# A change to a kernel

A Trainium2 kernel in Tile. Each change is traced through the code before it is run; then its result is given, and at the end why.

## The inputs

From the reference program:

~~~python
D_MODEL = 2048
BATCH = 1
SEQ = 512
DEPTH = 1
ROPE_THETA = 500000.0
EPS = 1e-6
A_GROUPS = 8
A_GROUP_DIM = 128
A_WIDTH = A_GROUPS * A_GROUP_DIM
CHUNK = 128
B_HEADS = 8
B_KV_HEADS = 2
B_HEAD_DIM = 128
B_WIDTH = B_HEADS * B_HEAD_DIM
IDX_HEADS = 16
IDX_DIM = 64
TOPK_MAX = 256
Q_BLOCK = 128
M_HEADS = 4
M_HEAD_DIM = 256
M_WIDTH = M_HEADS * M_HEAD_DIM
MEM_LEN = 256
SPLIT_SIZES = (
    A_WIDTH, A_WIDTH, A_WIDTH,
    B_WIDTH, B_KV_HEADS * B_HEAD_DIM, B_KV_HEADS * B_HEAD_DIM,
    B_WIDTH,
    IDX_HEADS * IDX_DIM, IDX_DIM, IDX_HEADS,
    M_WIDTH, M_WIDTH,
    D_MODEL, D_MODEL, D_MODEL,
)
D_IN = sum(SPLIT_SIZES)
SPLIT_OFFSETS = tuple(int(o) for o in np.cumsum(SPLIT_SIZES)[:-1])
kernel_name = 'hybrid_gmlp_dsa_memxattn_gated_block'
_first_inputs = setup_inputs
_narrow_inputs = setup_inputs
~~~

The reference program's inputs, by name, type and shape:

~~~text
x: float32 [1, 512, 2048]
mem: float32 [1, 256, 2048]
positions: int32 [1, 512]
norm_gain: float32 [1, 2048]
w_in: float32 [1, 2048, 14928]
gmlp_ln_gain: float32 [1, 1024]
gmlp_ln_bias: float32 [1, 1024]
spatial_w: float32 [1, 8, 128, 128]
spatial_b: float32 [1, 8, 128]
w_branch_a: float32 [1, 1024, 2048]
q_norm_gain: float32 [1, 128]
k_norm_gain: float32 [1, 128]
idx_k_ln_gain: float32 [1, 64]
idx_k_ln_bias: float32 [1, 64]
w_branch_b: float32 [1, 1024, 2048]
mem_norm_gain: float32 [1, 2048]
w_mem_kv: float32 [1, 2048, 2048]
mem_q_norm_gain: float32 [1, 256]
mem_k_norm_gain: float32 [1, 256]
w_branch_m: float32 [1, 1024, 2048]
w_out: float32 [1, 2048, 2048]
~~~

## The kernel

This version passes the check below.

~~~python
from collections import deque
from contextlib import ExitStack
import concourse.bass as bass
import concourse.tile as tile
from concourse import mybir
from concourse.masks import make_identity
from concourse._compat import with_exitstack
F32 = mybir.dt.float32
F32R = mybir.dt.float32r
BF16 = mybir.dt.bfloat16
I32 = mybir.dt.int32
AF = mybir.ActivationFunctionType
OP = mybir.AluOpType
AX = mybir.AxisListType
P = 128
D = 2048
T = 512
NT = T // P
KT = D // P
MEM = 256
EPS = 1e-6
TOPK = 128
FILL = -3.0e38
NEG = -1.0e30
O_AU, O_AV, O_AZ = 0, 1024, 2048
O_BQ, O_BK = 3072, 4096
O_BZ = 4608
O_IQ, O_IK = 5632, 6656
O_MQ, O_MZ = 6736, 7760
O_GA, O_GB, O_GM = 8784, 10832, 12880
D_IN = 14928
INV_FREQ = [
    1.0, 0.44036659598350525, 0.1939227432012558, 0.08539710193872452,
    0.03760603070259094, 0.016560440883040428, 0.007292664609849453, 0.0032114461064338684,
    0.0014142135623842478, 0.0006227724370546639, 0.00027424818836152554, 0.00012076973507646471,
    5.3182957344688475e-05, 2.34199997066753e-05, 1.0313385246263351e-05, 4.541670477919979e-06,
]
@with_exitstack
def hybrid_block(ctx: ExitStack, tc: tile.TileContext, a, out):
    nc = tc.nc
    V, S, G, PE, SP = nc.vector, nc.scalar, nc.gpsimd, nc.tensor, nc.sync
    pool = lambda name, bufs, **k: ctx.enter_context(tc.tile_pool(name=name, bufs=bufs, **k))
    const = pool("const", 1)
    hpool = pool("hpool", 1)
    ypool = pool("ypool", 1)
    wpool = pool("wpool", 3)
    big = pool("big", 7)
    mid = pool("mid", 4)
    tiny = pool("tiny", 4)
    ps_acc = pool("ps_acc", 4, space=bass.MemoryType.PSUM)
    ps_aux = pool("ps_aux", 4, space=bass.MemoryType.PSUM)
    dram = pool("dram", 1, space=bass.MemoryType.DRAM)
    def big8(shape, dt=F32):
        return big.tile(shape, dt, tag="b8", name="b8", padded_shape=[P, 2048] if len(shape) == 2 else None)
    def mid2(shape, dt=F32):
        return mid.tile(shape, dt, tag="s2", name="s2")
    def acc_bank():
        return ps_acc.tile([P, 512], F32, tag="acc", name="acc")
    def aux_bank():
        return ps_aux.tile([P, 512], F32, tag="aux", name="aux")
    tasks = deque()
    def submit(gen):
        tasks.append(gen)
        return gen
    credit = [0]
    def pump(budget):
        credit[0] += budget
        while credit[0] > 0 and tasks:
            try:
                credit[0] -= next(tasks[0])
            except StopIteration:
                tasks.popleft()
        if not tasks:
            credit[0] = 0
    def finish(gen):
        while gen in tasks:
            credit[0] = 0
            pump(1)
    ident = const.tile([P, P], F32, name="ident")
    make_identity(nc, ident)
    def row_bcast(name, src, n, eng=G):
        t = const.tile([P, n], F32, name=name)
        eng.dma_start(t, src.partition_broadcast(P) if src.ndim == 1 else src.to_broadcast([P, n]))
        return t
    CK = 2
    def split(hi, lo, src):
        S.copy(hi, src)
        V.tensor_tensor(lo, src, hi.bitcast(F32), op=OP.subtract)
    def chunks(w, c0, width, ktiles, with_load=None):
        wv = w.rearrange("(k p) c -> p k c", p=P)
        for k0 in range(0, ktiles, CK):
            raw = wpool.tile([P, CK, 512], F32, tag="raw", name="raw")
            if with_load:
                with_load(k0)
            for kk in range(CK) if with_load and k0 == 0 else (slice(0, CK),):
                k = k0 + kk if kk in range(CK) else slice(k0, k0 + CK)
                SP.dma_start(raw[:, kk, :width], wv[:, k, c0:c0 + width])
            for kk in range(CK):
                hi = wpool.tile([P, 512], F32R, tag="whi", name="whi", bufs=4)
                lo = wpool.tile([P, 512], F32R, tag="wlo", name="wlo", bufs=4)
                split(hi[:, :width], lo[:, :width], raw[:, kk, :width])
                yield k0 + kk, hi, lo
    def three(ps, lh, ll, rh, rl, first, last):
        PE.matmul(ps, lhsT=lh, rhs=rh, start=first, stop=False)
        PE.matmul(ps, lhsT=lh, rhs=rl, start=False, stop=False)
        PE.matmul(ps, lhsT=ll, rhs=rh, start=False, stop=last)
    def token_major(w, c0, act, ktiles, toks, width=512, budget=1900, make=None, with_load=None):
        ah, al = act
        ps = [acc_bank() for _ in toks]
        for k, hi, lo in chunks(w, c0, width, ktiles, with_load):
            if make:
                make(k)
            for i, t in enumerate(toks):
                ts = slice(t * P, (t + 1) * P)
                three(ps[i][:, :width], ah[:, k, ts], al[:, k, ts], hi[:, :width], lo[:, :width],
                      k == 0, k == ktiles - 1)
            pump(budget)
        return ps
    def feature_major(w, c0, act, ktiles, width=512, budget=1900):
        ah, al = act
        fs = [(f, min(P, width - f)) for f in range(0, width, P)]
        ps = [acc_bank() for _ in fs]
        for k, hi, lo in chunks(w, c0, width, ktiles):
            for i, (f, m) in enumerate(fs):
                PE.matmul(ps[i][:m], lhsT=hi[:, f:f + m], rhs=ah[:, k, :], start=(k == 0), stop=False)
                PE.matmul(ps[i][:m], lhsT=hi[:, f:f + m], rhs=al[:, k, :], start=False, stop=False)
                PE.matmul(ps[i][:m], lhsT=lo[:, f:f + m], rhs=ah[:, k, :], start=False, stop=(k == ktiles - 1))
            pump(budget)
        return ps
    def staggered(items, *stages):
        states = [list(it) for it in items]
        for i in range(len(states) + len(stages) - 1):
            for n in (0, *range(len(stages) - 1, 0, -1)):
                if 0 <= i - n < len(states):
                    yield stages[n](*states[i - n])
    def rstd(sums, n, scale, wide=False):
        if wide:
            t, r, u = mid2([P, n]), mid2([P, n]), mid2([P, n])
        else:
            t, r, u = (tiny.tile([P, n], F32, name=m, bufs=2) for m in ("rs_t", "rs_r", "rs_u"))
        V.tensor_scalar(t, sums, scale, EPS, op0=OP.mult, op1=OP.add)
        S.activation(u, t, AF.Sqrt)
        V.reciprocal(r, u)
        V.tensor_tensor(u, r, r, op=OP.mult)
        V.tensor_tensor(u, u, t, op=OP.mult)
        V.tensor_scalar(u, u, -0.5, 1.5, op0=OP.mult, op1=OP.add)
        V.tensor_tensor(r, r, u, op=OP.mult)
        return r
    mTh = ypool.tile([P, KT, MEM], F32R, tag="yh", name="mTh")
    mTl = ypool.tile([P, KT, MEM], F32R, tag="yl", name="mTl")
    hTh = hpool.tile([P, KT, T], F32R, tag="hh", name="hTh")
    hTl = hpool.tile([P, KT, T], F32R, tag="hl", name="hTl")
    hT = (hTh, hTl)
    w_in = a["w_in"]
    ones = const.tile([P, P], F32, name="ones")
    V.memset(ones, 1.0)
    mem_g = const.tile([P, KT], F32, name="mem_g")
    S.dma_start(mem_g, a["mem_norm_gain"])
    x_g = const.tile([P, KT], F32, name="x_g")
    S.dma_start(x_g, a["norm_gain"])
    score_all = const.tile([P, 9 * P], F32, name="score")
    mem_sq = score_all[:, :MEM]
    G.memset(mem_sq, 0.0)
    mem_raw = [big8([P, KT // 2, MEM]) for _ in range(2)]
    def mem_load(k):
        SP.dma_start(mem_raw[k // 8][:, k % 8:k % 8 + CK, :], a["mem"][:, k:k + CK, :])
    def mem_tile(k):
        m = mem_raw[k // 8][:, k % 8, :]
        S.activation(mTh[:, k, :], m, AF.Copy, scale=mem_g[:, k:k + 1])
        V.scalar_tensor_tensor(mTl[:, k, :], m, mem_g[:, k:k + 1], mTh[:, k, :].bitcast(F32),
                               op0=OP.mult, op1=OP.subtract)
        sq = mid2([P, MEM])
        G.tensor_tensor(sq, m, m, op=OP.mult)
        G.tensor_tensor(mem_sq, mem_sq, sq, op=OP.add)
    x_rb = []
    xs = []
    x_sum = []
    def x_squares():
        xs.extend(big8([P, 4, T]) for _ in range(4))
        acc = mid2([P, T])
        x_sum.append(acc)
        for k in range(KT):
            x = xs[k // 4][:, k % 4, :]
            if k % 2 == 0:
                SP.dma_start(xs[k // 4][:, k % 4:k % 4 + 2, :], a["xT"][:, k:k + 2, :])
            sq = mid2([P, T]) if k else acc
            V.tensor_tensor(sq, x, x, op=OP.mult)
            if k:
                V.tensor_tensor(acc, acc, sq, op=OP.add)
            yield 1200
    def x_scale():
        ss = aux_bank()
        PE.matmul(ss, lhsT=ones, rhs=x_sum[0], start=True, stop=True)
        x_rb.append(rstd(ss, T, 1.0 / D, wide=True))
    def x_tile(k):
        x = xs[k // 4][:, k % 4, :]
        V.scalar_tensor_tensor(x, x, x_g[:, k:k + 1], x_rb[0], op0=OP.mult, op1=OP.mult)
        split(hTh[:, k, :], hTl[:, k, :], x)
    inv = const.tile([P, 16], F32, name="inv")
    cc = const.tile([P, NT, 32], F32, name="cc")
    sn = const.tile([P, NT, 32], F32, name="sn")
    cc8 = const.tile([P, NT, 16], F32, name="cc8")
    sn8 = const.tile([P, NT, 16], F32, name="sn8")
    def rope_tables():
        import numpy as np
        for i, f in enumerate(INV_FREQ):
            G.memset(inv[:, i:i + 1], float(np.float32(f)))
        pos_i = const.tile([P, NT], I32, name="pos_i")
        SP.dma_start(pos_i, a["positions"].rearrange("b (t p) -> p (b t)", p=P), allow_slow_non_contiguous=True)
        pos = const.tile([P, NT], F32, name="pos")
        V.tensor_copy(pos, pos_i)
        ang = const.tile([P, NT, 16], F32, name="ang")
        kq = const.tile([P, NT, 16], F32, name="kq")
        V.tensor_tensor(ang, pos[:, :, None].to_broadcast([P, NT, 16]),
                        inv[:, None, :].to_broadcast([P, NT, 16]), op=OP.mult)
        for s in (20, 10, 0):
            whole = 2 * np.pi * 2.0 ** s
            c1 = np.floor(whole / 2.0 ** (s - 9)) * 2.0 ** (s - 9)
            c2 = np.floor((whole - c1) / 2.0 ** (s - 21)) * 2.0 ** (s - 21)
            c3 = whole - c1 - c2
            V.tensor_scalar(kq, ang, float(np.float32(1.0 / whole)), 12582912.0, op0=OP.mult, op1=OP.add)
            V.tensor_scalar(kq, kq, -12582912.0, None, op0=OP.add)
            for c in (c1, c2, c3):
                V.scalar_tensor_tensor(ang, kq, -float(c), ang, op0=OP.mult, op1=OP.add)
        V.tensor_scalar(ang, ang, 3.1415925, -3.1415925, op0=OP.min, op1=OP.max)
        S.activation(sn[:, :, 16:32], ang, AF.Sin)
        S.activation(kq, ang, AF.Sin, scale=0.5)
        yield 2500
        V.tensor_tensor(kq, kq, kq, op=OP.mult)
        V.tensor_scalar(cc[:, :, 0:16], kq, -2.0, 1.0, op0=OP.mult, op1=OP.add)
        V.tensor_copy(cc[:, :, 16:32], cc[:, :, 0:16])
        V.tensor_scalar(sn[:, :, 0:16], sn[:, :, 16:32], -1.0, None, op0=OP.mult)
        for d8, d in ((cc8, cc), (sn8, sn)):
            V.tensor_copy(d8.rearrange("p t (a i) -> p t a i", a=2),
                          d.rearrange("p t (a i two) -> p t a i two", a=2, two=2)[:, :, :, :, 0])
    def rope(q, c, s, half, toks):
        n, h = q.shape[1], q.shape[2]
        sh = [P, n, h, half]
        tmp = mid2([P, n, h, 2 * half])
        bc = lambda x, lo: x[:, toks, None, lo:lo + half].to_broadcast(sh)
        V.tensor_tensor(tmp[:, :, :, 0:half], q[:, :, :, half:2 * half], bc(s, 0), op=OP.mult)
        V.tensor_tensor(tmp[:, :, :, half:], q[:, :, :, 0:half], bc(s, half), op=OP.mult)
        for o in (0, half):
            V.tensor_tensor(q[:, :, :, o:o + half], q[:, :, :, o:o + half], bc(c, o), op=OP.mult)
        V.tensor_tensor(q[:, :, :, 0:2 * half], q[:, :, :, 0:2 * half], tmp, op=OP.add)
    def head_norm(q, gain):
        n, h, d = q.shape[1:]
        ss = tiny.tile([P, n * h], F32, name="hn_ss")
        for i in range(n):
            sq = mid2([P, h, d])
            S.activation(sq, q[:, i], AF.Square)
            V.tensor_reduce(ss[:, i * h:(i + 1) * h], sq, axis=AX.X, op=OP.add)
            yield 700
        r = rstd(ss, n * h, 1.0 / d)
        yield 800
        for i in range(n):
            V.tensor_tensor(q[:, i], q[:, i], r[:, i * h:(i + 1) * h, None].to_broadcast([P, h, d]), op=OP.mult)
            V.tensor_tensor(q[:, i], q[:, i], gain[:, None, :].to_broadcast([P, h, d]), op=OP.mult)
            yield 1200
    km = big8([P, 2, 1024])
    vm = big8([P, 2, 1024])
    mT = (mTh, mTl)
    w_kv = a["w_mem_kv"]
    mem_r = []
    def mem_scales():
        pt = aux_bank()
        for m in range(2):
            PE.matmul(pt[:, m:m + 1], lhsT=mem_sq[:, m * P:(m + 1) * P], rhs=ones[:, 0:1], start=True, stop=True)
        mem_r.append(rstd(pt[:, 0:2], 2, 1.0 / D))
        yield 500
    def mem_out(cg, ps):
        dst = km if cg < 2 else vm
        for m in range(2):
            S.activation(dst[:, m, (cg % 2) * 512:(cg % 2 + 1) * 512], ps[m], AF.Copy, scale=mem_r[0][:, m:m + 1])
        yield 100
    def late_scale(k):
        if k == 8:
            finish(x_sq)
            x_scale()
    for cg in range(4):
        ps = token_major(w_kv, cg * 512, mT, KT, (0, 1), budget=700, make={0: mem_tile, 3: late_scale}.get(cg),
                         with_load=None if cg else mem_load)
        if cg == 0:
            qg = row_bcast("qg", a["q_norm_gain"], P)
            kg = row_bcast("kg", a["k_norm_gain"], P)
            mqg = row_bcast("mqg", a["mem_q_norm_gain"], 256)
            mkg = row_bcast("mkg", a["mem_k_norm_gain"], 256)
            ikg = row_bcast("ikg", a["idx_k_ln_gain"], 64)
            ikb = row_bcast("ikb", a["idx_k_ln_bias"], 64)
            submit(mem_scales())
            submit(mem_out(cg, ps))
            x_sq = submit(x_squares())
        else:
            for _ in mem_out(cg, ps):
                pass
    kmT = big8([P, 8, MEM])
    def mem_keys():
        q = km.rearrange("p m (h d) -> p m h d", d=256)
        for m in range(2):
            yield from head_norm(q[:, m].rearrange("p (a h) d -> p a h d", a=2), mkg)
        for hd in range(0, 8, 2):
            pt = aux_bank().rearrange("p (a b) -> p a b", b=MEM)
            for j in range(2):
                for m in range(2):
                    PE.transpose(pt[:, j, m * P:(m + 1) * P], km[:, m, (hd + j) * P:(hd + j + 1) * P], ident)
            V.tensor_copy(kmT[:, hd:hd + 2, :], pt)
            yield 700
    ikh = const.tile([P, T], F32R, name="ikh")
    ikl = const.tile([P, T], F32R, name="ikl")
    iw = const.tile([P, NT, 16], F32, name="iw")
    bias_all = const.tile([P, 10 * P], BF16, name="bias")
    SC_AT = (None, 0, 2 * P, 5 * P)
    def packed(t, b, lead=0):
        o = 0 if b == 0 else SC_AT[b] + lead
        return t[:, o:o + (b + 1) * P]
    score = [None] + [packed(score_all, b) for b in range(1, NT)]
    bias = [packed(bias_all, b, P) for b in range(NT)]
    ik80 = mid2([80, T])
    def idx_keys():
        pt = aux_bank().rearrange("p (a b) -> p a b", b=P)
        for t in range(NT):
            PE.transpose(pt[:, t, :80], ik80[:, t * P:(t + 1) * P], ident[:80, :80])
        kx = mid2([P, NT, P])
        V.tensor_scalar(iw, pt[:, :, 64:80], 0.03125, None, op0=OP.mult)
        V.tensor_copy(kx[:, :, 0:64], pt[:, :, 0:64])
        yield 500
        x = kx[:, :, 0:64]
        st = tiny.tile([P, NT], F32, name="ik_s")
        sq = mid2([P, NT, 64])
        V.tensor_reduce(st, x, axis=AX.X, op=OP.add)
        V.tensor_scalar(st, st, 1.0 / 64, None, op0=OP.mult)
        V.tensor_tensor(x, x, st[:, :, None].to_broadcast([P, NT, 64]), op=OP.subtract)
        V.tensor_tensor(sq, x, x, op=OP.mult)
        V.tensor_reduce(st, sq, axis=AX.X, op=OP.add)
        yield 1300
        r = rstd(st, NT, 1.0 / 64)
        V.tensor_tensor(x, x, r[:, :, None].to_broadcast([P, NT, 64]), op=OP.mult)
        V.tensor_tensor(x, x, ikg[:, None, :].to_broadcast([P, NT, 64]), op=OP.mult)
        V.tensor_tensor(x, x, ikb[:, None, :].to_broadcast([P, NT, 64]), op=OP.add)
        rope(kx[:, :, None, 0:64], cc8, sn8, 8, slice(0, NT))
        V.tensor_copy(kx[:, :, 64:128], x)
        yield 2500
        pt = aux_bank()
        for t in range(NT):
            PE.transpose(pt[:, t * P:(t + 1) * P], kx[:, t, :], ident)
        split(ikh, ikl, pt)
        yield 600
    def idx_queries(g, q):
        rope(q.rearrange("p t (h d) -> p t h d", d=64), cc8, sn8, 8, slice(1, NT))
        yield 1500
        for half in range(2):
            qs = big8([P, 3, 4, 2, 64])
            src = q[:, :, half * 256:(half + 1) * 256].rearrange("p t (h d) -> p t h d", d=64)
            for t in range(3):
                S.copy(qs[:, t, :, 0, :].bitcast(F32R), src[:, t])
                V.tensor_tensor(qs[:, t, :, 1, :].bitcast(F32R), src[:, t], qs[:, t, :, 0, :], op=OP.subtract)
            yield 1200
            qT = big8([P, 4, 3 * P], F32R)
            for hh in range(4):
                pt = aux_bank()
                for t in range(3):
                    PE.transpose(pt[:, t * P:(t + 1) * P], qs[:, t, hh].rearrange("p a d -> p (a d)"), ident)
                V.tensor_copy(qT[:, hh, :], pt[:, :3 * P])
                yield 600
            for b in range(1, NT):
                n = (b + 1) * P
                sc = score[b]
                for hh in range(4):
                    h = g * 8 + half * 4 + hh
                    pl = aux_bank()
                    qb = qT[:, hh, (b - 1) * P:b * P]
                    PE.matmul(pl[:, :n], lhsT=qb, rhs=ikh[:, :n], start=True, stop=False)
                    PE.matmul(pl[:, :n], lhsT=qb, rhs=ikl[:, :n], start=False, stop=True)
                    rel = mid2([P, T])
                    S.activation(rel[:, :n], pl[:, :n], AF.Relu)
                    w = iw[:, b, h:h + 1]
                    if h == 0:
                        V.tensor_scalar(sc, rel[:, :n], w, None, op0=OP.mult)
                    else:
                        V.scalar_tensor_tensor(sc, rel[:, :n], w, sc, op0=OP.mult, op1=OP.add)
                    yield 600
    submit(rope_tables())
    for g in range(2):
        ps = token_major(w_in, O_IQ + g * 512, hT, KT, (1, 2, 3), make=None if g else x_tile, budget=1200 if g else 300)
        q = big8([P, 3, 512])
        for i in range(3):
            S.copy(q[:, i, :], ps[i])
        if g == 0:
            ik = feature_major(w_in, O_IK, hT, KT, width=80, budget=300)[0]
            S.copy(ik80, ik[:80])
            submit(idx_keys())
            mem_k = submit(mem_keys())
        submit(idx_queries(g, q))
    def causal(ap):
        G.affine_select(out=ap, in_=ap, pattern=[[-1, P]], compare_op=OP.is_ge, fill=NEG, base=0,
                        channel_multiplier=1)
    def top_k():
        G.memset(bias[0], 0.0)
        causal(bias[0])
        m8 = const.tile([P, 3, 8], F32, name="m8")
        for b in range(1, NT):
            d = score[b][:, b * P:(b + 1) * P]
            G.affine_select(out=d, in_=d, pattern=[[-1, P]], compare_op=OP.is_ge, fill=FILL, base=0,
                            channel_multiplier=1)
        yield 100
        for r in range(TOPK // 8):
            for b in range(1, NT):
                V.max(m8[:, b - 1, :], score[b])
                V.match_replace(score[b], m8[:, b - 1, :], score[b], FILL)
                yield 2.1 * P * (b + 1) + 150
        for b in range(1, NT):
            V.tensor_scalar(bias[b], score[b], FILL, NEG, op0=OP.not_equal, op1=OP.mult)
            causal(bias[b][:, b * P:(b + 1) * P])
            yield 500
    topk = submit(top_k())
    part = dram.tile([P, KT, T], F32, name="part")
    merged = {}
    def merge(w_branch, gcol, y, made, first, last):
        for cg in range(4):
            ps = feature_major(w_in, gcol + cg * 512, hT, KT)
            sg = big8([P, 4, T])
            for f in range(4):
                S.activation(sg[:, f, :], ps[f], AF.Sigmoid)
            finish(made)
            if not first:
                acc = big8([P, 4, T])
                G.dma_start(acc, part[:, cg * 4:cg * 4 + 4, :])
            ps = feature_major(w_branch, cg * 512, y, 8)
            for f in range(4):
                V.tensor_tensor(sg[:, f, :], sg[:, f, :], ps[f], op=OP.mult)
                if not first:
                    V.tensor_tensor(acc[:, f, :], acc[:, f, :], sg[:, f, :], op=OP.add)
            if last:
                merged[cg] = acc
            else:
                G.dma_start(part[:, cg * 4:cg * 4 + 4, :], sg if first else acc)
    def new_y():
        return (ypool.tile([P, 8, T], F32R, tag="yh", name="yh"), ypool.tile([P, 8, T], F32R, tag="yl", name="yl"))
    mem_qT = {}
    def mem_queries(g, q):
        yield from head_norm(q.rearrange("p t (h d) -> p t h d", d=256), mqg)
        qT = mem_qT[g] = big8([P, 4, T])
        for hd in range(4):
            pt = aux_bank()
            for t in range(NT):
                PE.transpose(pt[:, t * P:(t + 1) * P], q[:, t, hd * P:(hd + 1) * P], ident)
            S.copy(qT[:, hd, :], pt)
            yield 300
    def mem_attention(g, zs, y):
        qT = mem_qT[g]
        pT = big8([P, 4, T])
        sc = 256.0 ** -0.5
        prs = {}
        def weights(t):
            pl = aux_bank().rearrange("p (h m) -> p h m", m=MEM)
            for h in range(2):
                for dk in range(2):
                    PE.matmul(pl[:, h, :], lhsT=qT[:, 2 * h + dk, t * P:(t + 1) * P],
                              rhs=kmT[:, (2 * g + h) * 2 + dk, :], start=(dk == 0), stop=(dk == 1))
            st = tiny.tile([P, 3, 2], F32, name="ma_st")
            V.tensor_reduce(st[:, 0, :], pl, axis=AX.X, op=OP.max)
            V.tensor_scalar(st[:, 0, :], st[:, 0, :], -sc, None, op0=OP.mult)
            pr = prs[t] = mid2([P, 2, MEM])
            for h in range(2):
                S.activation(pr[:, h, :], pl[:, h, :], AF.Exp, bias=st[:, 0, h:h + 1], scale=sc,
                             accum_out=st[:, 1, h:h + 1])
            V.reciprocal(st[:, 2, :], st[:, 1, :])
            V.tensor_tensor(pr, pr, st[:, 2, :, None].to_broadcast([P, 2, MEM]), op=OP.mult)
            return 1400
        def turn(t):
            pr = prs.pop(t)
            pt = aux_bank().rearrange("p (a b) -> p a b", b=P)
            for j in range(4):
                PE.transpose(pt[:, j, :], pr[:, j // 2, (j % 2) * P:(j % 2 + 1) * P], ident)
            S.copy(pT[:, :, t * P:(t + 1) * P], pt)
            return 300
        yield from staggered([(t,) for t in range(NT)], weights, turn)
        for h in range(2):
            for dk in range(2):
                po = aux_bank()
                c = (2 * g + h) * 256 + dk * P
                for m in range(2):
                    PE.matmul(po, lhsT=vm[:, m, c:c + P], rhs=pT[:, 2 * h + m, :], start=(m == 0), stop=(m == 1))
                o = mid2([P, T])
                V.tensor_tensor(o, po, zs[:, 2 * h + dk, :], op=OP.mult)
                f = (2 * g + h) * 2 + dk
                split(y[0][:, f, :], y[1][:, f, :], o)
                yield 1300
    finish(mem_k)
    y = new_y()
    for g in range(2):
        ps = token_major(w_in, O_MQ + g * 512, hT, KT, range(NT))
        q = big8([P, NT, 512])
        for t in range(NT):
            S.copy(q[:, t, :], ps[t])
        submit(mem_queries(g, q))
        ps = feature_major(w_in, O_MZ + g * 512, hT, KT)
        zs = big8([P, 4, T])
        for f in range(4):
            S.activation(zs[:, f, :], ps[f], AF.Silu)
        last = submit(mem_attention(g, zs, y))
    merge(a["w_branch_m"], O_GM, y, last, True, False)
    ps = token_major(w_in, O_BK, hT, KT, range(NT))
    k_raw = big8([P, NT, 256])
    kTx = big8([P, 2, 2, T], F32R)
    vx = big8([P, 2, NT, 256], F32R)
    for t in range(NT):
        S.copy(k_raw[:, t, :], ps[t][:, 0:256])
        split(vx[:, 0, t, :], vx[:, 1, t, :], ps[t][:, 256:512])
    def turned(pair, src, c0):
        pt = aux_bank()
        for t in range(NT):
            PE.transpose(pt[:, t * P:(t + 1) * P], src[:, t, c0:c0 + P], ident)
        split(pair[0], pair[1], pt)
    def keys():
        k = k_raw.rearrange("p t (h d) -> p t h d", d=P)
        yield from head_norm(k, kg)
        rope(k, cc, sn, 16, slice(0, NT))
        yield 900
        for h in range(2):
            turned((kTx[:, 0, h, :], kTx[:, 1, h, :]), k_raw, h * P)
            yield 700
    submit(keys())
    def sparse_queries(q):
        qh = q.rearrange("p t (h d) -> p t h d", d=P)
        yield from head_norm(qh, qg)
        rope(qh, cc, sn, 16, slice(0, NT))
        yield 1800
    def sparse_attention(n, q, zs, y):
        for h0 in range(0, 4, 2):
            qT = big8([P, 2, 2, T], F32R)
            for h in range(2):
                turned((qT[:, 0, h, :], qT[:, 1, h, :]), q, (h0 + h) * P)
                yield 700
            pT = big8([P, 2, NT, 2, P], F32R)
            prs = {}
            def weights(b, h):
                w = (b + 1) * P
                wide = max(w, 256)
                pl = aux_bank()
                bs = slice(b * P, (b + 1) * P)
                three(pl[:, :wide], qT[:, 0, h, bs], qT[:, 1, h, bs], kTx[:, 0, n, :wide], kTx[:, 1, n, :wide],
                      True, True)
                pr = prs[b, h] = mid2([P, T])
                st = tiny.tile([P, 4], F32, name="sa_st")
                V.tensor_tensor_reduce(pr[:, :w], pl[:, :w], bias[b], scale=P ** -0.5, scalar=FILL,
                                       op0=OP.add, op1=OP.max, accum_out=st[:, 0:1])
                V.tensor_scalar(st[:, 1:2], st[:, 0:1], -1.0, None, op0=OP.mult)
                S.activation(pr[:, :w], pr[:, :w], AF.Exp, bias=st[:, 1:2], accum_out=st[:, 2:3])
                V.reciprocal(st[:, 3:4], st[:, 2:3])
                V.tensor_scalar(pr[:, :w], pr[:, :w], st[:, 3:4], None, op0=OP.mult)
                return 1.6 * w + 300
            def turn(b, h):
                pr = prs.pop((b, h))
                pt = aux_bank().rearrange("p (a c) -> p a c", c=P)
                for j in range(b + 1):
                    PE.transpose(pt[:, j, :], pr[:, j * P:(j + 1) * P], ident)
                split(pT[:, 0, :b + 1, h, :], pT[:, 1, :b + 1, h, :], pt[:, :b + 1, :])
                return 1.1 * (b + 1) * P + 70
            def values(b, h):
                if h == 0:
                    return 0
                po = aux_bank()[:, 0:256]
                vc = slice(n * P, (n + 1) * P)
                for j in range(b + 1):
                    three(po, vx[:, 0, j, vc], vx[:, 1, j, vc], pT[:, 0, j], pT[:, 1, j], j == 0, j == b)
                o = mid2([P, 2, P])
                f = slice(4 * n + h0, 4 * n + h0 + 2)
                bs = slice(b * P, (b + 1) * P)
                V.tensor_tensor(o, po.rearrange("p (h c) -> p h c", c=P), zs[:, h0:h0 + 2, bs], op=OP.mult)
                split(y[0][:, f, bs], y[1][:, f, bs], o)
                return 700
            yield from staggered([(b, h) for b in range(NT) for h in range(2)], weights, turn, values)
    finish(topk)
    y = new_y()
    for n in range(2):
        ps = token_major(w_in, O_BQ + n * 512, hT, KT, range(NT))
        q = big8([P, NT, 512])
        for t in range(NT):
            S.copy(q[:, t, :], ps[t])
        submit(sparse_queries(q))
        ps = feature_major(w_in, O_BZ + n * 512, hT, KT)
        zs = big8([P, 4, T])
        for f in range(4):
            S.activation(zs[:, f, :], ps[f], AF.Silu)
        last = submit(sparse_attention(n, q, zs, y))
    merge(a["w_branch_b"], O_GB, y, last, False, False)
    v = [None, None]
    for g in range(2):
        ps = token_major(w_in, O_AV + g * 512, hT, KT, range(NT))
        v[g] = big8([P, NT, 512])
        for t in range(NT):
            S.activation(v[g][:, t, :], ps[t], AF.Gelu_apprx_tanh)
    lnp = big8([P, 2, 1024])
    G.dma_start(lnp[:, 0, :], a["gmlp_ln_gain"].partition_broadcast(P))
    G.dma_start(lnp[:, 1, :], a["gmlp_ln_bias"].partition_broadcast(P))
    wsb = big8([P, 2, 1024])
    G.dma_start(wsb[:, 1, :], a["spatial_b"].rearrange("g t -> (g t)").partition_broadcast(P))
    wsT = wsb[:, 0, :].rearrange("p (g t) -> p g t", t=P)
    SP.dma_start(wsT, a["spatial_w"])
    G.affine_select(out=wsT, in_=wsT, pattern=[[0, 8], [1, P]], compare_op=OP.is_ge, fill=0.0, base=0,
                    channel_multiplier=-1)
    def gating_values():
        for t in range(NT):
            bs = tiny.tile([P, 2, 6], F32, name="bn_s")
            mv = tiny.tile([P, 2], F32, name="bn_a")
            for g in range(2):
                V.bn_stats(bs[:, g, :], v[g][:, t, :])
            V.bn_aggr(mv, bs)
            r = rstd(mv[:, 1:2], 1, 1.0)
            for g in range(2):
                x = v[g][:, t, :]
                c = slice(g * 512, (g + 1) * 512)
                V.tensor_scalar(x, x, mv[:, 0:1], r, op0=OP.subtract, op1=OP.mult)
                V.tensor_tensor(x, x, lnp[:, 0, c], op=OP.mult)
                V.tensor_tensor(x, x, lnp[:, 1, c], op=OP.add)
            yield 5000
    def gating(g2, u, y):
        for j in range(4):
            g = g2 * 4 + j
            pg = aux_bank()
            for c in range(NT):
                PE.matmul(pg[:, c * P:(c + 1) * P], lhsT=v[g2][:, c, j * P:(j + 1) * P], rhs=wsT[:, g, :],
                          start=True, stop=True)
            o = mid2([P, NT, P])
            V.tensor_tensor(o, pg.rearrange("p (c t) -> p c t", t=P),
                            wsb[:, 1, None, g * P:(g + 1) * P].to_broadcast([P, NT, P]), op=OP.add)
            o = o.rearrange("p c t -> p (c t)")
            V.tensor_tensor(o, o, u[:, j, :], op=OP.mult)
            split(y[0][:, g, :], y[1][:, g, :], o)
            yield 2500
    submit(gating_values())
    y = new_y()
    for g in range(2):
        ps = feature_major(w_in, O_AU + g * 512, hT, KT)
        u = big8([P, 4, T])
        for f in range(4):
            S.activation(u[:, f, :], ps[f], AF.Gelu_apprx_tanh)
        ps = feature_major(w_in, O_AZ + g * 512, hT, KT)
        for f in range(4):
            z = mid2([P, T])
            S.activation(z, ps[f], AF.Silu)
            V.tensor_tensor(u[:, f, :], u[:, f, :], z, op=OP.mult)
        last = submit(gating(g, u, y))
    merge(a["w_branch_a"], O_GA, y, last, False, True)
    gh = hpool.tile([P, KT, T], F32R, tag="hh", name="gh")
    gl = hpool.tile([P, KT, T], F32R, tag="hl", name="gl")
    for cg in range(4):
        for f in range(4):
            split(gh[:, cg * 4 + f, :], gl[:, cg * 4 + f, :], merged[cg][:, f, :])
    for cg in range(4):
        cs = slice(cg * 512, (cg + 1) * 512)
        ps = token_major(a["w_out"], cg * 512, (gh, gl), KT, range(NT))
        for t in range(NT):
            xr = mid2([P, 512])
            G.dma_start(xr, a["x"][t * P:(t + 1) * P, cs])
            V.tensor_tensor(xr, xr, ps[t], op=OP.add)
            (SP if cg == 3 else G).dma_start(out[t * P:(t + 1) * P, cs], xr)
_INS = ["x", "mem", "positions", "norm_gain", "w_in", "gmlp_ln_gain", "gmlp_ln_bias", "spatial_w", "spatial_b",
        "w_branch_a", "q_norm_gain", "k_norm_gain", "idx_k_ln_gain", "idx_k_ln_bias", "w_branch_b",
        "mem_norm_gain", "w_mem_kv", "mem_q_norm_gain", "mem_k_norm_gain", "w_branch_m", "w_out"]
def laid_out(inputs):
    import numpy as np
    arrays = {n: np.asarray(inputs[n]) if n == "positions" else np.asarray(inputs[n])[0] for n in _INS}
    tiles_first = lambda m: m.T.reshape(KT, P, -1).transpose(1, 0, 2)
    arrays["xT"] = tiles_first(arrays["x"])
    arrays["mem"] = tiles_first(arrays["mem"])
    for n in ("norm_gain", "mem_norm_gain"):
        arrays[n] = arrays[n].reshape(KT, P).T
    arrays["spatial_w"] = arrays["spatial_w"].transpose(2, 0, 1)
    return {n: np.ascontiguousarray(arr) for n, arr in arrays.items()}
def kernel(**inputs):
    import concourse.bacc as bacc
    from concourse.bass_utils import run_bass_kernel_spmd
    nc = bacc.Bacc("TRN2", target_bir_lowering=False, num_devices=1)
    arrays = laid_out(inputs)
    args = {n: nc.dram_tensor(n, arr.shape, mybir.dt.from_np(arr.dtype), kind="ExternalInput").ap()
            for n, arr in arrays.items()}
    out = nc.dram_tensor("out", (T, D), F32, kind="ExternalOutput").ap()
    with tile.TileContext(nc) as tc:
        hybrid_block(tc, args, out)
    r = run_bass_kernel_spmd(nc, [arrays], core_ids=[0])
    return r.results[0]["out"][None]
~~~

## The check

Each version is built for the chip and then run in the instruction-level simulator with its race detector on. The run must end, and the outputs must be finite and agree with the reference within bounds. A version can fail by a data race, a semaphore race, a deadlock, NaN or inf, wrong values, a read of memory that it has not written, or a refusal by the build. The simulator fills memory that was never written with NaN and refuses most reads of bytes that still belong to an earlier tile. Tile gives a tile its slot at its first write; tiles of one tag take their slots in the order in which the code first writes them, while other ready work may be reordered; a deadlock over slots is found when the kernel is built. The race detector takes semaphore waits and drains, with what follows from them, as order. Queue order serves between TensorE's matmuls and transposes, except in the row-tile case below; on another engine it does not order a compute instruction's write after an earlier compute instruction's read, whatever the distance. It also counts as data races, when nothing orders them, two engines on one PSUM bank and 32-partition quadrant, reads included; two matmuls from different row tiles of one tiling mode into one bank and quadrant; and two Pool instructions in which different Q7 cores both read or both write the same 16 partitions, the cores being counted from each operand's start partition. A wait on an engine's compute instruction covers its earlier compute instructions. Most reads of SBUF or PSUM bytes last written under another tensor's name are refused, padding included.

## Change 1, to the kernel above

~~~diff
--- before.py
+++ after.py
@@ -177,17 +177,15 @@
     x_sum = []
     def x_squares():
         xs.extend(big8([P, 4, T]) for _ in range(4))
-        acc = mid2([P, T])
-        x_sum.append(acc)
-        for k in range(KT):
+        x_sum.append(mid2([P, T]))
+    def x_pair(k0):
+        SP.dma_start(xs[k0 // 4][:, k0 % 4:k0 % 4 + 2, :], a["xT"][:, k0:k0 + 2, :])
+        for k in (k0, k0 + 1):
             x = xs[k // 4][:, k % 4, :]
-            if k % 2 == 0:
-                SP.dma_start(xs[k // 4][:, k % 4:k % 4 + 2, :], a["xT"][:, k:k + 2, :])
-            sq = mid2([P, T]) if k else acc
+            sq = mid2([P, T]) if k else x_sum[0]
             V.tensor_tensor(sq, x, x, op=OP.mult)
             if k:
-                V.tensor_tensor(acc, acc, sq, op=OP.add)
-            yield 1200
+                V.tensor_tensor(x_sum[0], x_sum[0], sq, op=OP.add)
     def x_scale():
         ss = aux_bank()
         PE.matmul(ss, lhsT=ones, rhs=x_sum[0], start=True, stop=True)
@@ -267,19 +265,28 @@
         for m in range(2):
             PE.matmul(pt[:, m:m + 1], lhsT=mem_sq[:, m * P:(m + 1) * P], rhs=ones[:, 0:1], start=True, stop=True)
         mem_r.append(rstd(pt[:, 0:2], 2, 1.0 / D))
-        yield 500
     def mem_out(cg, ps):
         dst = km if cg < 2 else vm
         for m in range(2):
             S.activation(dst[:, m, (cg % 2) * 512:(cg % 2 + 1) * 512], ps[m], AF.Copy, scale=mem_r[0][:, m:m + 1])
-        yield 100
+    def mem_evac(k):
+        if k == 4:
+            mem_scales()
+            mem_out(0, mem_ps[0])
+            x_squares()
+        if k >= 4 and k % 4 == 0:
+            x_pair((k - 4) // 2)
+    def x_pairs(k):
+        if k % 4 == 0:
+            x_pair(6 + k // 2)
     def late_scale(k):
         if k == 8:
-            finish(x_sq)
             x_scale()
+    hooks = (mem_tile, mem_evac, x_pairs, late_scale)
+    mem_ps = []
     for cg in range(4):
-        ps = token_major(w_kv, cg * 512, mT, KT, (0, 1), budget=700, make={0: mem_tile, 3: late_scale}.get(cg),
-                         with_load=None if cg else mem_load)
+        mem_ps.append(token_major(w_kv, cg * 512, mT, KT, (0, 1), budget=700, make=hooks[cg],
+                                  with_load=None if cg else mem_load))
         if cg == 0:
             qg = row_bcast("qg", a["q_norm_gain"], P)
             kg = row_bcast("kg", a["k_norm_gain"], P)
@@ -287,12 +294,8 @@
             mkg = row_bcast("mkg", a["mem_k_norm_gain"], 256)
             ikg = row_bcast("ikg", a["idx_k_ln_gain"], 64)
             ikb = row_bcast("ikb", a["idx_k_ln_bias"], 64)
-            submit(mem_scales())
-            submit(mem_out(cg, ps))
-            x_sq = submit(x_squares())
         else:
-            for _ in mem_out(cg, ps):
-                pass
+            mem_out(cg, mem_ps[cg])
     kmT = big8([P, 8, MEM])
     def mem_keys():
         q = km.rearrange("p m (h d) -> p m h d", d=256)
~~~

### Trace

1. The diff, hunk by hunk.
 - `x_squares` stops being a generator. It now only extends `xs` with four `big8` tiles (tag `b8`, 7 slots) and appends one `mid2` tile (tag `s2`, 4 slots) to `x_sum`.
 - New `x_pair(k0)`: one SP DMA of `xT[:, k0:k0+2, :]` into `xs[k0 // 4]`, then two squares and the additions into `x_sum[0]`.
 - `mem_scales` and `mem_out` lose their `yield` and become plain functions.
 - New hooks `mem_evac` (cg 1) and `x_pairs` (cg 2). `late_scale` (cg 3) drops `finish(x_sq)`.
 - `mem_ps` keeps every cg's pair of `acc` banks. The submits after cg 0 are gone, and the `else` branch calls `mem_out` directly.

2. Names and call forms. `mem_evac` reads `mem_ps[0]` while cg 1 is inside `token_major`. At that time `mem_ps` holds the cg 0 result, because the append for cg 0 has completed. `km` and `vm` are made above the loop. `mem_scales` fills `mem_r` before `mem_out(0, ...)` reads `mem_r[0]`. `mem_out` no longer yields, and no caller iterates over it or submits it. These bindings hold.

3. Can the PSUM banks jam? `ps_acc` has 4 slots. cg 0 takes two and cg 1 takes two, both first written at k = 0. cg 2 needs the first two back. Their readers are the two activations of `mem_out(0, mem_ps[0])`, written at cg 1, k = 4, so they stand before cg 2's first matmul in code order. cg 3 needs cg 1's banks, which `mem_out(1, ...)` reads after cg 1. The aux bank of `mem_scales` is read by the first `tensor_scalar` of `rstd` and then freed. No cycle appears.

4. The `mem_sq` operand. Pool adds all 16 squares during cg 0. The matmuls of `mem_scales` come later in code, at cg 1, k = 4, and read the same tile, so the dependence is tracked. The first trip to write `score_all` again is far later. This closes.

5. The `s2` slots. `x_sum[0]` takes one slot at its first write, which is `x_pair(0)` with k = 0, where `sq` is `x_sum[0]` itself. The later squares rotate through the other three, each released by its own addition. At cg 3, k = 8, `rstd(..., wide=True)` takes three more, giving 4 of 4 with `x_sum[0]`. The `x_sum[0]` slot is freed once the matmul on `ones` has read it. No shortage follows.

6. The `b8` slots by first write: `mem_raw[0]`, `mem_raw[1]`, then `km` (`mem_out(0)`), `xs[0]` (pair 0), `xs[1]` (pair 4), `xs[2]` (pair 8), `xs[3]` (pair 12), `vm` (`mem_out(2)` after cg 2). That is eight tiles on seven slots, and both `mem_raw` tiles have their last readers in cg 0. There is room for all of them.

7. Do the pairs cover all 16 k-tiles? `chunks` yields k = 0, 1, ..., 15 for `ktiles` = 16.
 - cg 1, `if k >= 4 and k % 4 == 0: x_pair((k - 4) // 2)`: k = 4 gives 0, k = 8 gives 2, k = 12 gives 4. Three pairs cover tiles 0 to 5.
 - cg 2, `if k % 4 == 0: x_pair(6 + k // 2)`: k = 0 gives 6, k = 4 gives 8, k = 8 gives 10, k = 12 gives 12. Four pairs cover tiles 6 to 13.
 - cg 3, `late_scale`: at k = 8 only `x_scale()` runs.
 The total is seven pairs, fourteen tiles. Pair 14 is never called.

8. Does anything else load tiles 14 and 15? The removed generator looped over `range(KT)` and issued the DMA at k = 14. The only remaining DMA from `a["xT"]` is the first line of `x_pair`. After `x_pair(12)`, `xs[3][:, 0:2, :]` is written and `xs[3][:, 2:4, :]` is not.

9. Who reads those bytes? In the first index group `token_major(..., make=None if g else x_tile)` calls `x_tile(k)` for every k up to 15. At k = 14, `x = xs[14 // 4][:, 14 % 4, :]` is `xs[3][:, 2, :]`, and `V.scalar_tensor_tensor(x, x, ...)` reads it before writing it. k = 15 does the same with index 3. Each is 2 KiB per partition out of an 8 KiB slot.

10. What lies in those bytes? If `xs[3]` takes a never-used slot, they were never written and hold the simulator's NaN fill. If it takes a slot released by `mem_raw`, the bytes still belong to that `[P, 8, 256]` tile, which filled all 8 KiB, and the read is refused. Either way the read is of memory this tile never wrote. It is certain on every schedule, since no instruction writes the bytes earlier.

11. Secondary effect. `x_sum[0]` lacks the squares of 256 of the 2048 features, so `rstd` would be too large by about sqrt(16/14), some 7 percent. That alone would be a wrong-value fault, but it gives no stop on its own before the read of step 9.

12. Engine legality of the new accesses. SP writes SBUF by DMA, VectorE multiplies and adds in SBUF, and ScalarE reads PSUM. The Trainium skill's PSUM page allows ScalarE and VectorE to read PSUM and says that DMA and GpSimd cannot, and no new line asks either to do so. No build refusal shows here.

13. Weighing. Slots, banks, and bindings close. The coverage count does not: tiles 14 and 15 of `xT` are never fetched, and `x_tile(14)` and `x_tile(15)` read them. The expected first failure is a read of unwritten or foreign bytes. If only the NaN fill were noticed, it would surface as NaN, which is the lesser alternative. The wrong sum ranks last.

Verdict before the run: it reads memory that it has not written, or goes out of bounds (chance of passing: 2 in 100).

### Result

The version read memory that it had not written, or went out of bounds.

~~~text
RuntimeError: Attempt to read data for sbuf tensor b8_459 (id: 105) accessed memory that's uninitialized
~~~

## Trying a fix

Steps 7 to 10 found it: pair 14 is never issued. The uninitialized tile b8_459 (id 105) is very likely xs[3], whose indices 2 and 3 x_tile(14) and x_tile(15) read. A repair must call x_pair(14) before x_scale at cg 3, k = 8, which also completes x_sum[0].

~~~diff
--- before.py
+++ after.py
@@ -281,4 +281,6 @@
             x_pair(6 + k // 2)
     def late_scale(k):
+        if k == 0:
+            x_pair(14)
         if k == 8:
             x_scale()
~~~

The eighth pair fills xs[3][:, 2:4, :] and adds the last two squares before x_scale reads x_sum[0], so all 16 tiles are loaded and summed. It takes no new b8 tile; its two s2 squares are freed by their additions before rstd takes three. The remaining risk is a fault elsewhere in the hook order, such as a slot cycle, but the build already finished with those hooks. Chance of passing: 94 in 100.

The patched version passed the check.

The run confirms that the patch cures the fault: the missing pair is loaded and summed, and every part of the change is kept. It adds no order beyond what the new load and squares need, but puts that work into cg 3, ahead of `x_scale()`. By the code, a further call of `x_pair(14)` in `x_pairs`, at k = 14, should serve as well (not run). The run does not show which slot `xs[3]` held, and the patched version was not run on a chip.

## Why change 1 failed

The check states the rule: a read of memory that was never written fails. Before the change, one loop over `range(KT)` issued a load at every even k, and `finish(x_sq)` ran it to its end before `x_scale()`.

A chip would be harmed too (not run). The code shows that features 1792 to 2047 of the input would be whatever SBUF held, and that the sum behind `rstd` would lack their squares.

The trace in hindsight. The trace's forecast was right. Step 7 decided it by running both hooks by hand, and step 9 found the reader. Step 10 left open whether the slot was fresh or released by `mem_raw`. The word "uninitialized" confirms a read of unwritten memory, but the message does not print the slot's history. The short sum of step 11 was a second effect of the same omission; the patched version does not have it, since `x_pair(14)` adds those squares too.

To carry over. When a loop over all tiles is split into calls placed in several hooks, list every index that the calls cover and compare it with the range that the later reader walks.
